# A change to a kernel

A Trainium2 kernel in Tile for eight cores. Each change is traced through the code before it is run; then its result is given, and at the end why.

## The inputs

From the reference program:

~~~python
D_MODEL = 1024
BATCH = 1
SEQ = 256
DEPTH = 2
CHUNK = 64
PLE_DIM = 256
N_MIXERS = 2
N_LAYERS_A = (DEPTH + 1) // 2
N_LAYERS_B = DEPTH // 2
EPS = 1e-6
GMLP_BLOCK = 128
GMLP_DIM = 2 * D_MODEL
GMLP_GROUPS = 8
GMLP_GROUP_DIM = GMLP_DIM // GMLP_GROUPS
MLSTM_INNER = 2 * D_MODEL
MLSTM_HEADS = 8
MLSTM_HEAD_DIM = MLSTM_INNER // MLSTM_HEADS
MLSTM_CONV = 4
QKV_BLOCK = 4
QKV_NBLK = MLSTM_INNER // QKV_BLOCK
D_FF = 2816
N_EXPERTS = 8
TOP_K = 2
kernel_name = 'hybrid_gmlp_mlstm_moe_streaming'
~~~

The reference program's inputs, by name, type and shape, before any split over the cores:

~~~text
x: bfloat16 [1, 256, 1024]
p: bfloat16 [2, 1, 256, 256]
norm_mix: bfloat16 [2, 1024]
norm_ffn: bfloat16 [2, 1024]
norm_ple: bfloat16 [2, 1024]
norm_final: bfloat16 [1024]
ga_w_in: bfloat16 [1, 1024, 4096]
ga_ln_g: bfloat16 [1, 2048]
ga_ln_b: bfloat16 [1, 2048]
ga_w_s: bfloat16 [1, 8, 128, 128]
ga_b_s: bfloat16 [1, 8, 128]
ga_w_out: bfloat16 [1, 2048, 1024]
mb_w_in: bfloat16 [1, 1024, 4096]
mb_conv_w: bfloat16 [1, 4, 2048]
mb_conv_b: bfloat16 [1, 2048]
mb_wq: bfloat16 [1, 512, 4, 4]
mb_wk: bfloat16 [1, 512, 4, 4]
mb_wv: bfloat16 [1, 512, 4, 4]
mb_w_gate: bfloat16 [1, 6144, 16]
mb_b_gate: bfloat16 [1, 16]
mb_norm_g: bfloat16 [1, 2048]
mb_skip: bfloat16 [1, 2048]
mb_w_out: bfloat16 [1, 2048, 1024]
fd_w_gate: bfloat16 [1, 1024, 2816]
fd_w_up: bfloat16 [1, 1024, 2816]
fd_w_down: bfloat16 [1, 2816, 1024]
fe_router: bfloat16 [1, 1024, 8]
fe_w_gate: bfloat16 [1, 8, 1024, 2816]
fe_w_up: bfloat16 [1, 8, 1024, 2816]
fe_w_down: bfloat16 [1, 8, 2816, 1024]
ple_w_proj: bfloat16 [2, 256, 1024]
ple_w_gate: bfloat16 [2, 1024, 1024]
~~~

## The kernel

This version passes the check below. Parts that the changes do not touch are left out, as marked.

~~~python
import concourse.bass as bass
from concourse import mybir
C8 = ("core_a", "core_b", "hbm")
GROUPS = [list(range(8))]
BF = mybir.dt.bfloat16
F32 = mybir.dt.float32
I32 = mybir.dt.int32
ALU = mybir.AluOpType
ACT = mybir.ActivationFunctionType
AX = mybir.AxisListType
EPS = 1e-6
CAP = 128
PBYTES = 46 * 1024
REGIONS = {
    "a": "x_tok h_tok x_oc vg uT ctb vh gT gtmp0 gtmp1 lbf bsf onf rsw lbr bsr ws wT aT sg0 sg1 vst vsr p_tok t1_0 t1_1",
    "b": "szT zt sxT xcT qT kT va xmT gpart grecv fe lf zer Bc ar Mr mrow enm W PT hn oT o10 o11 dj",
    "c": "hs y esg0 esg1 eat0 eat1 xgf htb hb hrt sel selw swT rtf x5t x6 yout iota lgr",
}
def input_shard_spec():
    return {
        "norm_ffn": (None, C8),
        "norm_ple": (None, C8),
# ... lines 23 to 43 left out
        "ple_w_proj": (None, None, C8),
        "ple_w_gate": (None, None, C8),
    }
def kernel(tc, ins, outs):
    nc = tc.nc
    V, A, P, T, S = nc.vector, nc.scalar, nc.gpsimd, nc.tensor, nc.sync
    out = outs[0]
    from contextlib import ExitStack
    with ExitStack() as st:
        wp = st.enter_context(tc.sbuf_pool(name="wp", bufs=1))
        sb = st.enter_context(tc.sbuf_pool(name="sb", bufs=1))
        pp = st.enter_context(tc.psum_pool(name="pp", bufs=8))
        def ps(shape, dt=F32):
            return pp.tile(shape, dt, name="ps", tag="ps")
        slots, cursor = {}, {"p": 0, "a": 0, "b": 0, "c": 0}
        region = {n: r for r, names in REGIONS.items() for n in names.split()}
        def sbt(shape, dt, name, tag=None):
            size = 2 if dt == BF else 4
            for d in shape[1:]:
                size *= d
            size = (size + 31) // 32 * 32
            key = tag or name
            if key not in slots:
                r = region.get(key, "p")
                slots[key] = (cursor[r] + (0 if r == "p" else PBYTES), size)
                cursor[r] += size
                assert r != "p" or cursor[r] <= PBYTES, cursor
            off, cap = slots[key]
            assert size <= cap, name
            return sb.tile(shape, dt, name=name, offset=off)
        def wtile(shape, off, name):
            return wp.tile(shape, BF, name=name, offset=off)
        pend = []
        def load(o, i):
            d = S.dma_start(out=o, in_=i)
            for g in pend:
                tc.add_manual_dep(
                    d.ins, g.ins.name,
                    mybir.DependencyInfo(mybir.DependencyClass.Sync, mybir.DependencyReason.DATA), reason="pace")
            return d
        def gate(inst):
            pend.clear()
            pend.append(inst)
        x_tok = sbt([128, 2, 1024], BF, "x_tok")
        for b in range(2):
            S.dma_start(out=x_tok[:, b], in_=ins["x"][0, b * 128:(b + 1) * 128, :])
        prA = sbt([10, 128], BF, "prA")
        A.dma_start(out=prA[0:8], in_=ins["norm_mix"][0].rearrange("(c f) -> c f", f=128))
        A.dma_start(out=prA[8:10], in_=ins["ga_ln_g"].rearrange("l (c f) -> (l c) f", f=128))
# ... lines 93 to 102 left out
        S.dma_start(out=lbr[:], in_=ins["ga_ln_b"][:, :])
        gout = wtile([128, 2, 1024], 8192, "gout")
        S.dma_start(out=gout[:], in_=ins["ga_w_out"][0].rearrange("(c p) f -> p c f", p=128))
        x_oc = sbt([128, 2, 128], BF, "x_oc")
        S.dma_start(out=x_oc[:], in_=ins["x"][0, :, bass.ds(pid * 128, 128)].rearrange("(b p) f -> p b f", p=128))
        fdg = wtile([128, 8, 352], 12288, "fdg")
        fdu = wtile([128, 8, 352], 17920, "fdu")
        fdd = wtile([128, 3, 1024], 23552, "fdd")
        S.dma_start(out=fdg[:], in_=ins["fd_w_gate"][0].rearrange("(c p) f -> p c f", p=128))
        ident = sbt([128, 128], BF, "ident")
        P.memset(ident[:], 0.0)
        P.affine_select(out=ident[:], in_=ident[:], pattern=[[-1, 128]], compare_op=ALU.not_equal,
                        fill=1.0, base=0, channel_multiplier=1)
        epst = sbt([128, 1], F32, "epst")
        V.memset(epst[:], EPS)
        warm = sbt([128, 1], F32, "warm")
        A.activation(out=warm[:], in_=epst[:], func=ACT.Sqrt)
        def preload(func):
            A.activation(out=warm[:], in_=epst[:], func=func)
        ones = sbt([128, 128], BF, "ones")
        V.memset(ones[:], 1.0)
        onesf = sbt([128, 128], F32, "onesf")
        V.memset(onesf[:], 1.0)
        wsrc = sbt([128, 256], BF, "wsrc")
        V.memset(wsrc[:], 0.0)
        def warm_pe(n):
            wps = ps([128, 256])
            for _ in range(n):
                T.matmul(wps[:], lhsT=ones[:], rhs=wsrc[:], start=True, stop=True)
        warm_pe(20)
        identf = sbt([128, 128], F32, "identf")
        P.tensor_copy(identf[:], ident[:])
        prB = sbt([20, 128], BF, "prB")
        NF, NP, NM1, CW, CB, NG, SK = 0, 2, 4, 5, 13, 15, 17
        for o, n, src in (
            (NF, 2, ins["norm_ffn"][:, :]),
            (NP, 2, ins["norm_ple"][:, :]),
            (CW, 8, ins["mb_conv_w"][0].rearrange("j (c f) -> (j c) f", f=128)),
            (CB, 2, ins["mb_conv_b"].rearrange("l (c f) -> (l c) f", f=128)),
            (NG, 2, ins["mb_norm_g"].rearrange("l (c f) -> (l c) f", f=128)),
            (SK, 2, ins["mb_skip"].rearrange("l (c f) -> (l c) f", f=128)),
        ):
            P.dma_start(out=prB[o:o + n], in_=src)
        S.dma_start(out=prB[NM1:NM1 + 1], in_=ins["norm_mix"][1:2, bass.ds(pid * 128, 128)])
        gfr = sbt([1, 128], BF, "gfr")
        P.dma_start(out=gfr[:], in_=ins["norm_final"].rearrange("(o f) -> o f", o=1))
        wq4 = sbt([128, 3, 2, 4], BF, "wq4")
        for i, nm in enumerate(("mb_wq", "mb_wk", "mb_wv")):
            P.dma_start(out=wq4[:, i], in_=ins[nm][0].rearrange("(c n) i j -> (n i) c j", c=2))
        bgc = sbt([16, 1], BF, "bgc")
        P.dma_start(out=bgc[:], in_=ins["mb_b_gate"].rearrange("o g -> g o"))
        rtb = sbt([128, 8], BF, "rtb")
        P.dma_start(out=rtb[:], in_=ins["fe_router"][0])
        def load_fd():
            load(fdu[:], ins["fd_w_up"][0].rearrange("(c p) f -> p c f", p=128))
            load(fdd[:, 0:2, :], ins["fd_w_down"][0, 0:256, :].rearrange("(c p) f -> p c f", p=128))
            load(fdd[0:96, 2, :], ins["fd_w_down"][0, 256:352, :])
        pw = [wtile([128, 8, 128], 41984 + l * 2560, f"pw{l}") for l in range(2)]
        pj = [wtile([128, 2, 128], 41984 + l * 2560 + 2048, f"pj{l}") for l in range(2)]
        p_tok = sbt([128, 2, 2, 256], BF, "p_tok")
        def load_ple():
            load(p_tok[:], ins["p"].rearrange("l o (b t) f -> t (l o b) f", b=2).rearrange("t (l b) f -> t l b f", l=2))
            for l in range(2):
                load(pj[l][:], ins["ple_w_proj"][l].rearrange("(c p) f -> p c f", p=128))
                load(pw[l][:], ins["ple_w_gate"][l].rearrange("(c p) f -> p c f", p=128))
        wgt = sbt([128, 3, 2, 16], BF, "wgt")
        min_ = wtile([128, 8, 2, 256], 29696, "min_")
        mout = wtile([128, 2, 1024], 37888, "mout")
        def load_mlstm():
            wgv = ins["mb_w_gate"][0].rearrange("(k r) g -> k r g", k=3)
            for k in range(3):
                load(wgt[:, k], wgv[k, bass.ds(pid * 256, 256), :].rearrange("(c p) g -> p c g", p=128))
            mv = ins["mb_w_in"][0].rearrange("(c p) f -> p c f", p=128)
            for xz in range(2):
                load(min_[:, :, xz, :], mv[:, :, bass.ds(pid * 256 + xz * 2048, 256)])
            load(mout[:], ins["mb_w_out"][0].rearrange("(c p) f -> p c f", p=128))
        NCH, NA = 11, 7
# ... lines 180 to 182 left out
        chunks = {}
        def load_piece(n):
            for _ in range(n):
                k = sum(len(c) for c in chunks.values())
                if k == 3 * NCH:
                    return
                j, i = divmod(k, 3)
                off = 47104 + j * 12288 if j < NA else (j - NA) * 12288 if j < NA + 3 else 47104 + (j - NA - 3) * 12288
                c = chunks.setdefault(j, [])
                if i < 2:
                    t = wtile([128, 8, 256], off + 4096 * i, f"e{i}_{j}")
                    load(t[:], (eg_v, eu_v)[i][:, :, j * 256:(j + 1) * 256])
                else:
                    t = wtile([128, 2, 1024], off + 8192, f"ed{j}")
                    load(t[:], ed_v[:, 2 * j:2 * j + 2, :])
                c.append(t)
        def rsqrt(o, i, scale=1.0, bias=None):
            A.activation(out=o, in_=i, func=ACT.Sqrt, scale=scale, bias=epst[:] if bias is None else bias)
            V.reciprocal(o, o)
        nt = sbt([128, 4], I32, "nt")
        na = sbt([128, 4], F32, "na")
        nb = sbt([128, 4], F32, "nb")
        def newton_rsqrt(y, v, n):
            t, a, b = nt[:, 0:n], na[:, 0:n], nb[:, 0:n]
            V.tensor_scalar(out=t, in0=v.bitcast(I32), scalar1=1, scalar2=None, op0=ALU.logical_shift_right)
            V.tensor_scalar(out=y.bitcast(I32), in0=t, scalar1=-1.0, scalar2=1597463007.0, op0=ALU.mult, op1=ALU.add)
            for _ in range(3):
                V.tensor_tensor(out=a, in0=y, in1=y, op=ALU.mult)
                V.scalar_tensor_tensor(out=b, in0=a, scalar=-0.5, in1=v, op0=ALU.mult, op1=ALU.mult)
                V.scalar_tensor_tensor(out=y, in0=b, scalar=1.5, in1=y, op0=ALU.add, op1=ALU.mult)
        def exchange(send, x):
            recv = sbt([128, 8, 256], BF, "recv")
            xr = ps([128, 256])
            T.matmul(xr[:], lhsT=identf[:], rhs=x[:], start=True, stop=False)
            with tc.collective(replica_groups=GROUPS, shared_outs=[recv[:]], sems=1) as cc:
                inc = cc.remote_dma_broadcast_einops(recv[:], send[:], remote_sem=cc.sems[0], rearrange="R p S t -> S p R t")
                w = cc.wait_inc(cc.sems[0], inc, acquire=[recv[:]])
            for r in range(8):
                T.matmul(xr[:], lhsT=ident[:], rhs=recv[:, r], start=False, stop=r == 7)
            return xr, w
        def proj_exchange(w, a, x):
            send = sbt([128, 8, 256], BF, "send")
            n = len(a)
            for q in range(4):
                po = ps([128, 2, 256])
                for m in (2 * q, 2 * q + 1):
                    for k in range(n):
                        T.matmul(po[:, m % 2], lhsT=w[k][:, m * 128:(m + 1) * 128], rhs=a[k], start=k == 0, stop=k == n - 1)
                if q % 2:
                    A.activation(out=send[:, 2 * q:2 * q + 2], in_=po[:], func=ACT.Copy)
                else:
                    V.tensor_copy(send[:, 2 * q:2 * q + 2], po[:])
            return exchange(send, x)
        def gather(h, hpat, hr, s, sr, spat):
            with tc.collective(replica_groups=GROUPS, shared_outs=[hr[:], sr[:]], sems=2) as cc:
                i0 = cc.remote_dma_broadcast_einops(hr[:], h[:], remote_sem=cc.sems[0], repeat=hpat)
                i1 = cc.remote_dma_broadcast_einops(sr[:], s[:], remote_sem=cc.sems[1], repeat=spat)
                w0 = cc.wait_inc(cc.sems[0], i0, acquire=[hr[:]])
                cc.wait_inc(cc.sems[1], i1, acquire=[sr[:]])
            return w0
        def sumsq(x_ps):
            sq = sbt([128, 256], BF, "sq")
            A.activation(out=sq[:], in_=x_ps[:], func=ACT.Square)
            s_ps = ps([128, 2])
            for b in range(2):
                T.matmul(s_ps[:, b:b + 1], lhsT=sq[:, b * 128:(b + 1) * 128], rhs=ones[:, 0:1], start=True, stop=True)
            return s_ps
        def norm_gather(x_ps, gcol, name):
            xg = sbt([128, 256], BF, "xg")
            V.tensor_scalar(out=xg[:], in0=x_ps[:], scalar1=gcol, scalar2=None, op0=ALU.mult)
            s_ps = sumsq(x_ps)
            sp = sbt([128, 2], F32, "sp")
            V.tensor_copy(sp[:], s_ps[:])
            x = sbt([128, 256], F32, name, tag="x" + str(int(name[1]) % 2))
            A.activation(out=x[:], in_=x_ps[:], func=ACT.Copy)
            hr = sbt([128, 8, 256], BF, "hr", tag="hT")
            sr = sbt([128, 8, 2], F32, "sr")
            w = gather(xg, "R p t -> S p R t", hr, sp, sr, "R p b -> S p R b")
            return x, hr, sr, w
        def rstd_of(sr):
            v = sbt([128, 2], F32, "rv")
            V.tensor_reduce(out=v[:], in_=sr[:].rearrange("p r b -> p b r"), axis=AX.X, op=ALU.add)
            V.tensor_scalar(out=v[:], in0=v[:], scalar1=1.0 / 1024, scalar2=EPS, op0=ALU.mult, op1=ALU.add)
            r = sbt([128, 2], F32, "rstd")
            newton_rsqrt(r[:], v[:], 2)
            return r
        def row_of(r):
            rb = sbt([128, 2, 128], F32, "rb")
            r_ps = ps([128, 256])
            for b in range(2):
                V.tensor_scalar(out=rb[:, b], in0=onesf[:], scalar1=r[:, b:b + 1], scalar2=None, op0=ALU.mult)
                T.matmul(r_ps[:, b * 128:(b + 1) * 128], lhsT=rb[:, b], rhs=identf[:], start=True, stop=True)
            row = sbt([128, 256], F32, "row")
            A.activation(out=row[:], in_=r_ps[:], func=ACT.Copy)
            return row
        pa_ps = ps([128, 10], BF)
        T.transpose(pa_ps[:], prA[:], ident[0:10, 0:10])
        pa = sbt([128, 10], F32, "pa")
        V.tensor_copy(pa[:], pa_ps[:])
        h_tok = sbt([128, 2, 1024], BF, "h_tok")
        ss = sbt([128, 2], F32, "ss")
        A.activation(out=h_tok[:, 0], in_=x_tok[:, 0], func=ACT.Square, accum_out=ss[:, 0:1])
        V.scalar_tensor_tensor(out=h_tok[:, 1], in0=x_tok[:, 1], scalar=1.0, in1=x_tok[:, 1], op0=ALU.mult,
                               op1=ALU.mult, accum_out=ss[:, 1:2])
        rs0 = sbt([128, 2], F32, "rs0")
        hT = sbt([128, 8, 256], BF, "hT")
        tps = [ps([128, 4, 256], BF) for _ in range(2)]
        for b in range(2):
            rsqrt(rs0[:, b:b + 1], ss[:, b:b + 1], 1.0 / 1024)
            V.tensor_scalar(out=h_tok[:, b], in0=x_tok[:, b], scalar1=rs0[:, b:b + 1], scalar2=None, op0=ALU.mult)
            for c in range(8):
                T.transpose(tps[c // 4][:, c % 4, b * 128:(b + 1) * 128], h_tok[:, b, c * 128:(c + 1) * 128], ident[:])
        preload(ACT.Gelu)
        for c in range(8):
            if c % 2:
                A.activation(out=hT[:, c], in_=tps[c // 4][:, c % 4], func=ACT.Copy, scale=pa[:, c:c + 1])
            else:
                V.tensor_scalar(out=hT[:, c], in0=tps[c // 4][:, c % 4], scalar1=pa[:, c:c + 1], scalar2=None, op0=ALU.mult)
        v_ps = [ps([128, 256]) for _ in range(2)]
        vg = sbt([128, 2, 256], F32, "vg")
        vst = sbt([128, 2, 6], F32, "vst")
        for b in range(2):
            for k in range(8):
                T.matmul(v_ps[b][:], lhsT=hT[:, k, b * 128:(b + 1) * 128], rhs=gin[:, k, 1, :], start=k == 0, stop=k == 7)
            A.activation(out=vg[:, b], in_=v_ps[b][:], func=ACT.Gelu)
            V.bn_stats(out=vst[:, b], in_=vg[:, b])
        vsr = sbt([128, 8, 2, 6], F32, "vsr")
        with tc.collective(replica_groups=GROUPS, shared_outs=[vsr[:]], sems=1) as cc:
            inc = cc.remote_dma_broadcast_einops(vsr[:], vst[:], remote_sem=cc.sems[0], repeat="R p b f -> S p R b f")
            w = cc.wait_inc(cc.sems[0], inc, acquire=[vsr[:]])
        gate(w)
        load_fd()
        u_ps = [ps([128, 256]) for _ in range(2)]
        uT = sbt([128, 2, 256], F32, "uT")
        for ct in range(2):
            for k in range(8):
                T.matmul(u_ps[ct][:], lhsT=gin[:, k, 0, ct * 128:(ct + 1) * 128], rhs=hT[:, k, :], start=k == 0, stop=k == 7)
            A.activation(out=uT[:, ct], in_=u_ps[ct][:], func=ACT.Gelu)
        preload(ACT.Silu)
        x0 = sbt([128, 256], F32, "x0")
        xo_ps = ps([128, 256], BF)
        for b in range(2):
            T.transpose(xo_ps[:, b * 128:(b + 1) * 128], x_oc[:, b], ident[:])
        V.tensor_copy(x0[:], xo_ps[:])
        wT = sbt([128, 128], BF, "wT")
        w_ps = ps([128, 128], BF)
        T.transpose(w_ps[:], ws[:], ident[:])
        V.tensor_copy(wT[:], w_ps[:])
        V.memset(wT[64:128, 0:64], 0.0)
        r_ps = ps([1, 128])
        T.matmul(r_ps[:], lhsT=ones[:, 0:1], rhs=wT[:], start=True, stop=True)
        rsw = sbt([1, 128], F32, "rsw")
        V.tensor_copy(rsw[:], r_ps[:])
        lbf = sbt([1, 256], F32, "lbf")
        P.tensor_copy(lbf[:], lbr[:])
        bsf = sbt([1, 128], F32, "bsf")
        P.tensor_copy(bsf[:], bsr[:])
        ct_ps = ps([128, 2, 128])
        for ct in range(2):
            T.matmul(ct_ps[:, ct], lhsT=lbf[:, ct * 128:(ct + 1) * 128], rhs=rsw[:], start=True, stop=False)
            T.matmul(ct_ps[:, ct], lhsT=onesf[0:1, :], rhs=bsf[:], start=False, stop=True)
        ctb = sbt([128, 2, 128], F32, "ctb")
        V.tensor_copy(ctb[:], ct_ps[:])
        vh = sbt([128, 2, 256], BF, "vh")
        mv2 = sbt([128, 2, 2], F32, "mv2")
        vrv = sbt([128, 2], F32, "vrv")
        vrs = sbt([128, 2], F32, "vrs")
        for b in range(2):
            V.bn_aggr(out=mv2[:, b], in_=vsr[:, :, b, :])
        V.tensor_scalar(out=vrv[:], in0=mv2[:, :, 1], scalar1=EPS, scalar2=None, op0=ALU.add)
        newton_rsqrt(vrs[:], vrv[:], 2)
        for b in range(2):
            V.tensor_scalar(out=vh[:, b], in0=vg[:, b], scalar1=mv2[:, b, 0:1], scalar2=vrs[:, b:b + 1],
                            op0=ALU.subtract, op1=ALU.mult)
        gT = sbt([128, 2, 256], BF, "gT")
        for ct in range(2):
            mx = ps([128, 2, 128])
            for b in range(2):
                T.matmul(mx[:, b], lhsT=vh[:, b, ct * 128:(ct + 1) * 128], rhs=wT[:], start=True, stop=True)
            tmp = sbt([128, 2, 128], F32, f"gtmp{ct}")
            V.scalar_tensor_tensor(out=tmp[:], in0=mx[:], scalar=pa[:, 8 + ct:9 + ct],
                                   in1=ctb[:, ct].unsqueeze(1).broadcast_to([128, 2, 128]), op0=ALU.mult, op1=ALU.add)
            V.tensor_tensor(out=gT[:, ct], in0=tmp[:].rearrange("p b t -> p (b t)"), in1=uT[:, ct], op=ALU.mult)
        pb_ps = ps([128, 20], BF)
        T.transpose(pb_ps[:, 0:19], prB[0:19], ident[0:19, 0:19])
        pb = sbt([128, 20], F32, "pb")
        A.activation(out=pb[:, 0:19], in_=pb_ps[:, 0:19], func=ACT.Copy)
        def col(i):
            return pb[:, i:i + 1]
        x_ps, w = proj_exchange([gout[:, 0], gout[:, 1]], [gT[:, 0], gT[:, 1]], x0)
        gate(w)
        load_ple()
        x1, hr, sr, w = norm_gather(x_ps, col(NF), "x1")
        gate(w)
        load_mlstm()
        load_piece(3)
        row = None
        FT = [(0, 128), (128, 128), (256, 96)]
        aT = sbt([128, 3, 256], BF, "aT")
        for m, (f0, fn) in enumerate(FT):
            g_ps = ps([128, 2, 256])
            for i, wt in enumerate((fdg, fdu)):
                for k in range(8):
                    T.matmul(g_ps[0:fn, i], lhsT=wt[:, k, f0:f0 + fn], rhs=hr[:, k, :], start=k == 0, stop=k == 7)
            if row is None:
                row = row_of(rstd_of(sr))
            t1 = sbt([128, 256], F32, f"t1_{m % 2}")
            V.tensor_tensor(out=t1[0:fn], in0=g_ps[0:fn, 0], in1=row[0:fn], op=ALU.mult)
            sg = sbt([128, 256], F32, f"sg{m % 2}")
            A.activation(out=sg[0:fn], in_=t1[0:fn], func=ACT.Silu)
            P.tensor_tensor(out=sg[0:fn], in0=sg[0:fn], in1=row[0:fn], op=ALU.mult)
            V.tensor_tensor(out=aT[0:fn, m], in0=sg[0:fn], in1=g_ps[0:fn, 1], op=ALU.mult)
        x_ps, w = proj_exchange([fdd[0:fn, m] for m, (f0, fn) in enumerate(FT)],
                                [aT[0:fn, m] for m, (f0, fn) in enumerate(FT)], x1)
        gate(w)
        load_piece(1)
        x2, hr, sr, w = norm_gather(x_ps, col(NP), "x2")
        gate(w)
        load_piece(2)
        pT = sbt([128, 2, 2, 256], BF, "pT")
        for l in range(2):
            for c in range(2):
                pt2 = ps([128, 2, 128], BF)
                for b in range(2):
                    T.transpose(pt2[:, b], p_tok[:, l, b, c * 128:(c + 1) * 128], ident[:])
                A.activation(out=pT[:, l, c].rearrange("p (b t) -> p b t", b=2), in_=pt2[:], func=ACT.Copy)
        emb = []
        for l in range(2):
            e_ps = ps([128, 2, 128])
            for b in range(2):
                for k in range(2):
                    T.matmul(e_ps[:, b], lhsT=pT[:, l, k, b * 128:(b + 1) * 128], rhs=pj[l][:, k], start=k == 0, stop=k == 1)
            e = sbt([128, 2, 128], F32, f"emb{l}")
            A.activation(out=e[:], in_=e_ps[:], func=ACT.Copy, scale=0.5)
            emb.append(e)
        def ple(l, hr, sr, dt):
            g_ps = ps([128, 2, 128])
            for b in range(2):
                for k in range(8):
                    T.matmul(g_ps[:, b], lhsT=hr[:, k, b * 128:(b + 1) * 128], rhs=pw[l][:, k], start=k == 0, stop=k == 7)
            r = rstd_of(sr)
            rh = sbt([128, 2], F32, "rh")
            V.tensor_scalar(out=rh[:], in0=r[:], scalar1=0.5, scalar2=None, op0=ALU.mult)
            th = sbt([128, 2, 128], F32, "th")
            t2 = sbt([128, 2, 128], dt, f"t2_{l}")
            for b in range(2):
                A.activation(out=th[:, b], in_=g_ps[:, b], func=ACT.Tanh, scale=rh[:, b:b + 1])
            V.scalar_tensor_tensor(out=t2[:].rearrange("p b c -> p (b c)"), in0=th[:].rearrange("p b c -> p (b c)"), scalar=1.0,
                                   in1=emb[l][:].rearrange("p b c -> p (b c)"), op0=ALU.add, op1=ALU.mult)
            return t2
        x_ps = ps([128, 256])
        T.matmul(x_ps[:], lhsT=identf[:], rhs=x2[:], start=True, stop=False)
        t2 = ple(0, hr, sr, BF)
        for b in range(2):
            T.matmul(x_ps[:, b * 128:(b + 1) * 128], lhsT=t2[:, b], rhs=ident[:], start=False, stop=b == 1)
        x3, hr, sr, w = norm_gather(x_ps, col(NM1), "x3")
        gate(w)
        load_piece(3)
        blk = sbt([128, 32], BF, "blk")
        V.memset(blk[:], 1.0)
        P.affine_select(out=blk[:], in_=blk[:], pattern=[[-4, 32]], compare_op=ALU.is_ge, fill=0.0, base=0,
                        channel_multiplier=1)
        P.affine_select(out=blk[:], in_=blk[:], pattern=[[4, 32]], compare_op=ALU.is_ge, fill=0.0, base=3,
                        channel_multiplier=-1)
        cmask = sbt([128, 256], F32, "cmask")
        P.memset(cmask[:], 0.0)
        P.affine_select(out=cmask[:], in_=cmask[:], pattern=[[1, 256]], compare_op=ALU.is_ge, fill=-1e30, base=0,
                        channel_multiplier=-1)
        bd = sbt([128, 3, 2, 32, 4], BF, "bd")
        for i in range(3):
            for ct in range(2):
                P.tensor_tensor(out=bd[:, i, ct], in0=wq4[:, i, ct].unsqueeze(1).broadcast_to([128, 32, 4]),
                                in1=blk[:].unsqueeze(2).broadcast_to([128, 32, 4]), op=ALU.mult)
        def bdm(i, ct):
            return bd[:, i, ct].rearrange("p n j -> p (n j)")
        bdT = sbt([128, 6, 128], BF, "bdT")
        for i in range(3):
            t_ps = ps([128, 2, 128], BF)
            for ct in range(2):
                T.transpose(t_ps[:, ct], bdm(i, ct), ident[:])
            V.tensor_copy(bdT[:, 2 * i:2 * i + 2], t_ps[:])
        G_ps = ps([128, 2, 2, 16])
        for ct in range(2):
            T.matmul(G_ps[:, 0, ct], lhsT=bdT[:, 0 + ct], rhs=wgt[:, 0, ct], start=True, stop=False)
            T.matmul(G_ps[:, 0, ct], lhsT=bdT[:, 2 + ct], rhs=wgt[:, 1, ct], start=False, stop=True)
            T.matmul(G_ps[:, 1, ct], lhsT=bdT[:, 4 + ct], rhs=wgt[:, 2, ct], start=True, stop=True)
        Gw = sbt([128, 2, 2, 16], BF, "Gw")
        V.tensor_copy(Gw[:], G_ps[:])
        bq = sbt([128, 2, 128], BF, "bq")
        V.tensor_scalar(out=bq[:], in0=bd[:, 0].rearrange("p c n j -> p c (n j)"), scalar1=1.0 / 16, scalar2=None, op0=ALU.mult)
        dg = sbt([128, 4, 2, 128], BF, "dg")
        for j in range(4):
            for ct in range(2):
                P.tensor_scalar(out=dg[:, j, ct], in0=ident[:], scalar1=col(CW + 2 * j + ct), scalar2=None, op0=ALU.mult)
        b8 = sbt([16, 1], F32, "b8")
        V.tensor_scalar(out=b8[:], in0=bgc[:], scalar1=0.125, scalar2=None, op0=ALU.mult)
        xmT = sbt([128, 2, 260], BF, "xmT")
        V.memset(xmT[:, :, 0:4], 0.0)
        szT = sbt([128, 2, 256], F32, "szT")
        m_pss = []
        for ct in range(2):
            m_ps = ps([128, 256])
            m_pss.append(m_ps)
            for k in range(8):
                T.matmul(m_ps[:], lhsT=min_[:, k, 0, ct * 128:(ct + 1) * 128], rhs=hr[:, k, :], start=k == 0, stop=k == 7)
            if ct == 0:
                row = row_of(rstd_of(sr))
        for ct in range(2):
            V.tensor_tensor(out=xmT[:, ct, 4:260], in0=m_pss[ct][:], in1=row[:], op=ALU.mult)
        xcT = sbt([128, 2, 256], BF, "xcT")
        for ct in range(2):
            c_ps = ps([128, 256])
            for j in range(4):
                T.matmul(c_ps[:], lhsT=dg[:, j, ct], rhs=xmT[:, ct, 1 + j:257 + j], start=j == 0, stop=j == 3)
            A.activation(out=xcT[:, ct], in_=c_ps[:], func=ACT.Silu, bias=col(CB + ct))
        ga_ps = ps([16, 256])
        for ct in range(2):
            T.matmul(ga_ps[:], lhsT=Gw[:, 0, ct], rhs=xcT[:, ct], start=ct == 0, stop=False)
            T.matmul(ga_ps[:], lhsT=Gw[:, 1, ct], rhs=xmT[:, ct, 4:260], start=False, stop=ct == 1)
        gpart = sbt([16, 256], F32, "gpart")
        V.tensor_scalar(out=gpart[:], in0=ga_ps[:], scalar1=b8[:], scalar2=None, op0=ALU.add)
        grecv = sbt([8, 2, 256], F32, "grecv")
        with tc.collective(replica_groups=GROUPS, shared_outs=[grecv[:]], sems=1) as cc:
            inc = cc.remote_dma_broadcast_einops(grecv[:], gpart[:], remote_sem=cc.sems[0], rearrange="R (g S) f -> S R g f")
            w = cc.wait_inc(cc.sems[0], inc, acquire=[grecv[:]])
        gate(w)
        load_piece(5)
        zt = sbt([128, 256], F32, "zt")
        for ct in range(2):
            z_ps = ps([128, 256])
            for k in range(8):
                T.matmul(z_ps[:], lhsT=min_[:, k, 1, ct * 128:(ct + 1) * 128], rhs=hr[:, k, :], start=k == 0, stop=k == 7)
            V.tensor_tensor(out=zt[:], in0=z_ps[:], in1=row[:], op=ALU.mult)
            A.activation(out=szT[:, ct], in_=zt[:], func=ACT.Tanh, scale=0.5)
            P.tensor_scalar(out=szT[:, ct], in0=szT[:, ct], scalar1=0.5, scalar2=0.5, op0=ALU.mult, op1=ALU.add)
        preload(ACT.Exp)
        sxT = sbt([128, 2, 256], F32, "sxT")
        qT = sbt([128, 2, 256], BF, "qT")
        kT = sbt([128, 2, 256], BF, "kT")
        for ct in range(2):
            P.tensor_scalar(out=sxT[:, ct], in0=xcT[:, ct], scalar1=col(SK + ct), scalar2=None, op0=ALU.mult)
            q_ps = ps([128, 2, 256])
            T.matmul(q_ps[:, 0], lhsT=bq[:, ct], rhs=xcT[:, ct], start=True, stop=True)
            T.matmul(q_ps[:, 1], lhsT=bdm(1, ct), rhs=xcT[:, ct], start=True, stop=True)
            A.activation(out=qT[:, ct], in_=q_ps[:, 0], func=ACT.Copy)
            V.tensor_copy(kT[:, ct], q_ps[:, 1])
        va = sbt([128, 2, 257], BF, "va")
        V.memset(va[:, :, 256:257], 1.0)
        for j in range(2):
            vv = ps([128, 256])
            for ct in range(2):
                T.matmul(vv[:, ct * 128:(ct + 1) * 128], lhsT=xmT[:, ct, 4 + j * 128:4 + (j + 1) * 128], rhs=bdm(2, ct),
                         start=True, stop=True)
            A.activation(out=va[:, j, 0:256], in_=vv[:], func=ACT.Copy)
        sT = [ps([128, 256]) for _ in range(2)]
        for j in range(2):
            for ct in range(2):
                T.matmul(sT[j][:, j * 128:], lhsT=kT[:, ct, j * 128:(j + 1) * 128], rhs=qT[:, ct, j * 128:], start=ct == 0, stop=ct == 1)
        gg = ps([128, 2, 256])
        T.matmul(gg[:].rearrange("p g t -> p (g t)"), lhsT=onesf[0:8, :], rhs=grecv[:].rearrange("p g t -> p (g t)"), start=True, stop=True)
        fe = sbt([128, 256], F32, "fe")
        A.activation(out=fe[:], in_=gg[:, 1], func=ACT.Abs)
        A.activation(out=fe[:], in_=fe[:], func=ACT.Exp, scale=-1.0)
        A.activation(out=fe[:], in_=fe[:], func=ACT.Ln, bias=1.0)
        preload(ACT.Exp)
        lf = sbt([128, 256], F32, "lf")
        V.scalar_tensor_tensor(out=lf[:], in0=gg[:, 1], scalar=0.0, in1=fe[:], op0=ALU.min, op1=ALU.subtract)
# ... lines 550 to 552 left out
        V.tensor_tensor_scan(out=Bc[:], data0=lf[:], data1=zer[:], initial=0.0, op0=ALU.add, op1=ALU.add)
        ar = sbt([128, 256], F32, "ar")
        V.tensor_tensor(out=ar[:], in0=gg[:, 0], in1=Bc[:], op=ALU.subtract)
        Mr = sbt([128, 256], F32, "Mr")
        V.tensor_tensor_scan(out=Mr[:], data0=ar[:], data1=zer[:], initial=0.0, op0=ALU.max, op1=ALU.max)
        mrow = sbt([128, 256], F32, "mrow")
        P.tensor_tensor(out=mrow[:], in0=Bc[:], in1=Mr[:], op=ALU.add)
# ... lines 560 to 563 left out
        PT = sbt([128, 2, 256], BF, "PT")
        W = sbt([128, 2, 256], F32, "W")
        for j in range(2):
            V.scalar_tensor_tensor(out=dj[:], in0=ar[:, j * 128:(j + 1) * 128], scalar=1.0, in1=identf[:], op0=ALU.mult,
                                   op1=ALU.mult, accum_out=acol[:, j:j + 1])
            n = 256 - j * 128
            V.tensor_tensor(out=W[:, j, j * 128:], in0=cmask[:, 0:n], in1=Mr[:, j * 128:], op=ALU.subtract)
            A.activation(out=W[:, j, j * 128:], in_=W[:, j, j * 128:], func=ACT.Exp, bias=acol[:, j:j + 1])
            V.tensor_tensor(out=PT[:, j, j * 128:], in0=sT[j][:, j * 128:], in1=W[:, j, j * 128:], op=ALU.mult)
        A.activation(out=enm[:], in_=mrow[:], func=ACT.Exp, scale=-1.0)
        preload(ACT.Sqrt)
        for j in range(2):
            V.scalar_tensor_tensor(out=dj[:], in0=enm[:, j * 128:(j + 1) * 128], scalar=1.0, in1=identf[:], op0=ALU.mult,
# ... lines 577 to 581 left out
        for i in range(2):
# ... lines 583 to 589 left out
            V.tensor_tensor(out=d, in0=d, in1=n_ps[:, 256:257], op=ALU.max)
            V.tensor_scalar(out=d, in0=d, scalar1=d, scalar2=EPS, op0=ALU.mult, op1=ALU.mult)
            rsqrt(d, d, 1.0, nmv[:, i, 1:2])
            V.tensor_scalar(out=hn[:, i], in0=n_ps[:, 0:256], scalar1=nmv[:, i, 0:1], scalar2=d, op0=ALU.subtract, op1=ALU.mult)
        oT = sbt([128, 2, 256], BF, "oT")
        for ct in range(2):
            hT_ps = ps([128, 256], BF)
            for i in range(2):
                T.transpose(hT_ps[:, i * 128:(i + 1) * 128], hn[:, i, ct * 128:(ct + 1) * 128], ident[:])
            o1 = sbt([128, 256], F32, f"o1{ct}")
            V.scalar_tensor_tensor(out=o1[:], in0=hT_ps[:], scalar=col(NG + ct), in1=sxT[:, ct], op0=ALU.mult, op1=ALU.add)
            V.tensor_tensor(out=oT[:, ct], in0=o1[:], in1=szT[:, ct], op=ALU.mult)
        preload(ACT.Silu)
        x_ps, w = proj_exchange([mout[:, 0], mout[:, 1]], [oT[:, 0], oT[:, 1]], x3)
        gate(w)
        load_piece(1)
        rtf = sbt([128, 8], F32, "rtf")
        P.tensor_copy(rtf[:], rtb[:])
        xgf = sbt([128, 256], F32, "xgf")
        V.tensor_scalar(out=xgf[:], in0=x_ps[:], scalar1=col(NF + 1), scalar2=None, op0=ALU.mult)
        hb = sbt([128, 256], BF, "hb")
        A.activation(out=hb[:], in_=x_ps[:], func=ACT.Copy, scale=col(NF + 1))
        sq = sbt([128, 256], BF, "sq")
        A.activation(out=sq[:], in_=x_ps[:], func=ACT.Square)
# ... lines 614 to 626 left out
        A.activation(out=x4[:], in_=x_ps[:], func=ACT.Copy)
# ... lines 628 to 634 left out
        P.affine_select(out=big[:], in_=big[:], pattern=[[1, 8], [-1, 8]], compare_op=ALU.not_equal, fill=1.0, base=0,
                        channel_multiplier=0)
# ... lines 637 to 639 left out
        P.affine_select(out=triu[:], in_=ones[:], pattern=[[1, 128]], compare_op=ALU.is_gt, fill=0.0, base=0,
                        channel_multiplier=-1)
# ... lines 642 to 644 left out
        V.tensor_reduce(out=ls[:].rearrange("p e b -> p (e b)"), in_=lgr[:].rearrange("p r f -> p f r"), axis=AX.X, op=ALU.add)
# ... lines 646 to 649 left out
        V.tensor_tensor(out=lo8[:], in0=ls[:, 0:8, :], in1=oh[:].unsqueeze(2).broadcast_to([128, 8, 2]), op=ALU.mult)
        lo = sbt([128, 2], F32, "lo")
        V.tensor_reduce(out=lo[:], in_=lo8[:].rearrange("p e b -> p b e"), axis=AX.X, op=ALU.add)
        mkf = sbt([128, 2], F32, "mkf")
        mk = sbt([128, 2], BF, "mk")
        V.tensor_tensor(out=mk[:], in0=lo[:], in1=top[:, :, 1], op=ALU.is_ge)
        V.tensor_tensor(out=mkf[:], in0=lo[:], in1=top[:, :, 1], op=ALU.is_ge)
# ... lines 657 to 675 left out
        V.tensor_scalar(out=rv[:], in0=ls[:, 8], scalar1=1.0 / 1024, scalar2=EPS, op0=ALU.mult, op1=ALU.add)
# ... lines 677 to 726 left out
        A.activation(out=y[:, 0:512], in_=y_ps[0][:], func=ACT.Copy)
        V.tensor_copy(y[:, 512:], y_ps[1][:])
        x_ps, w = proj_exchange([y[:]], [swT[:]], x4)
        x5, hr, sr, w = norm_gather(x_ps, col(NP + 1), "x5")
# ... lines 731 to 734 left out
        A.activation(out=x5t[:], in_=x5_ps[:], func=ACT.Copy)
# ... lines 736 to 738 left out
        V.tensor_tensor(out=x6[:], in0=x5t[:], in1=t2[:], op=ALU.add)
        x6g = sbt([128, 2, 128], BF, "x6g")
        V.tensor_tensor(out=x6g[:], in0=x6[:], in1=gfb[:].unsqueeze(1).broadcast_to([128, 2, 128]), op=ALU.mult)
# ... lines 742 to 749 left out
        V.tensor_reduce(out=v6[:], in_=s6r[:].rearrange("p r b -> p b r"), axis=AX.X, op=ALU.add)
# ... lines 751 to 753 left out
        V.tensor_scalar(out=yo[:, 0], in0=yr[:, :, 0], scalar1=r6[:, 0:1], scalar2=None, op0=ALU.mult)
        S.dma_start(out=out[0, 0:128, :], in_=yo[:, 0].rearrange("p r f -> p (r f)"))
        A.activation(out=yo[:, 1], in_=yr[:, :, 1], func=ACT.Copy, scale=r6[:, 1:2])
        S.dma_start(out=out[0, 128:256, :], in_=yo[:, 1].rearrange("p r f -> p (r f)"))
~~~

## The check

Each version is built for the chip and then run in the instruction-level simulator with its race detector on. The run must end, and the outputs must be finite and agree with the reference within bounds. A version can fail by a data race, a semaphore race, a deadlock, NaN or inf, wrong values, a read of memory that it has not written, or a refusal by the build. The simulator fills memory that was never written with NaN and refuses most reads of bytes that still belong to an earlier tile. Tile gives a tile its slot at its first write; tiles of one tag take their slots in the order in which the code first writes them, while other ready work may be reordered; a deadlock over slots is found when the kernel is built.

## Change 1, to the kernel above

~~~diff
--- before.py
+++ after.py
@@ -50,6 +50,7 @@
     out = outs[0]
     from contextlib import ExitStack
     with ExitStack() as st:
+        st.enter_context(tc.manual_schedule(engines={mybir.EngineType.PE, mybir.EngineType.Activation, mybir.EngineType.DVE}))
         wp = st.enter_context(tc.sbuf_pool(name="wp", bufs=1))
         sb = st.enter_context(tc.sbuf_pool(name="sb", bufs=1))
         pp = st.enter_context(tc.psum_pool(name="pp", bufs=8))
@@ -109,27 +110,27 @@
         fdu = wtile([128, 8, 352], 17920, "fdu")
         fdd = wtile([128, 3, 1024], 23552, "fdd")
         S.dma_start(out=fdg[:], in_=ins["fd_w_gate"][0].rearrange("(c p) f -> p c f", p=128))
+        epst = sbt([128, 1], F32, "epst")
+        V.memset(epst[:], EPS)
+        wsrc = sbt([128, 512], BF, "wsrc")
+        V.memset(wsrc[:], 0.0)
+        ones = sbt([128, 128], BF, "ones")
+        V.memset(ones[:], 1.0)
+        onesf = sbt([128, 128], F32, "onesf")
+        V.memset(onesf[:], 1.0)
         ident = sbt([128, 128], BF, "ident")
         P.memset(ident[:], 0.0)
         P.affine_select(out=ident[:], in_=ident[:], pattern=[[-1, 128]], compare_op=ALU.not_equal,
                         fill=1.0, base=0, channel_multiplier=1)
-        epst = sbt([128, 1], F32, "epst")
-        V.memset(epst[:], EPS)
         warm = sbt([128, 1], F32, "warm")
-        A.activation(out=warm[:], in_=epst[:], func=ACT.Sqrt)
         def preload(func):
             A.activation(out=warm[:], in_=epst[:], func=func)
-        ones = sbt([128, 128], BF, "ones")
-        V.memset(ones[:], 1.0)
-        onesf = sbt([128, 128], F32, "onesf")
-        V.memset(onesf[:], 1.0)
-        wsrc = sbt([128, 256], BF, "wsrc")
-        V.memset(wsrc[:], 0.0)
-        def warm_pe(n):
-            wps = ps([128, 256])
+        def busy_pe(n):
+            wps = ps([128, 512])
             for _ in range(n):
                 T.matmul(wps[:], lhsT=ones[:], rhs=wsrc[:], start=True, stop=True)
-        warm_pe(20)
+        preload(ACT.Sqrt)
+        busy_pe(9)
         identf = sbt([128, 128], F32, "identf")
         P.tensor_copy(identf[:], ident[:])
         prB = sbt([20, 128], BF, "prB")
@@ -206,7 +207,7 @@
             t, a, b = nt[:, 0:n], na[:, 0:n], nb[:, 0:n]
             V.tensor_scalar(out=t, in0=v.bitcast(I32), scalar1=1, scalar2=None, op0=ALU.logical_shift_right)
             V.tensor_scalar(out=y.bitcast(I32), in0=t, scalar1=-1.0, scalar2=1597463007.0, op0=ALU.mult, op1=ALU.add)
-            for _ in range(3):
+            for _ in range(2):
                 V.tensor_tensor(out=a, in0=y, in1=y, op=ALU.mult)
                 V.scalar_tensor_tensor(out=b, in0=a, scalar=-0.5, in1=v, op0=ALU.mult, op1=ALU.mult)
                 V.scalar_tensor_tensor(out=y, in0=b, scalar=1.5, in1=y, op0=ALU.add, op1=ALU.mult)
@@ -272,32 +273,32 @@
             for b in range(2):
                 V.tensor_scalar(out=rb[:, b], in0=onesf[:], scalar1=r[:, b:b + 1], scalar2=None, op0=ALU.mult)
                 T.matmul(r_ps[:, b * 128:(b + 1) * 128], lhsT=rb[:, b], rhs=identf[:], start=True, stop=True)
-            row = sbt([128, 256], F32, "row")
-            A.activation(out=row[:], in_=r_ps[:], func=ACT.Copy)
-            return row
+            return r_ps
         pa_ps = ps([128, 10], BF)
         T.transpose(pa_ps[:], prA[:], ident[0:10, 0:10])
         pa = sbt([128, 10], F32, "pa")
-        V.tensor_copy(pa[:], pa_ps[:])
         h_tok = sbt([128, 2, 1024], BF, "h_tok")
         ss = sbt([128, 2], F32, "ss")
+        rs0 = sbt([128, 2], F32, "rs0")
+        hT = sbt([128, 8, 256], BF, "hT")
+        tps = [[ps([128, 4, 128], BF) for _ in range(2)] for _ in range(2)]
         A.activation(out=h_tok[:, 0], in_=x_tok[:, 0], func=ACT.Square, accum_out=ss[:, 0:1])
+        V.tensor_copy(pa[:], pa_ps[:])
         V.scalar_tensor_tensor(out=h_tok[:, 1], in0=x_tok[:, 1], scalar=1.0, in1=x_tok[:, 1], op0=ALU.mult,
                                op1=ALU.mult, accum_out=ss[:, 1:2])
-        rs0 = sbt([128, 2], F32, "rs0")
-        hT = sbt([128, 8, 256], BF, "hT")
-        tps = [ps([128, 4, 256], BF) for _ in range(2)]
         for b in range(2):
             rsqrt(rs0[:, b:b + 1], ss[:, b:b + 1], 1.0 / 1024)
             V.tensor_scalar(out=h_tok[:, b], in0=x_tok[:, b], scalar1=rs0[:, b:b + 1], scalar2=None, op0=ALU.mult)
+        preload(ACT.Gelu)
+        for b in range(2):
             for c in range(8):
-                T.transpose(tps[c // 4][:, c % 4, b * 128:(b + 1) * 128], h_tok[:, b, c * 128:(c + 1) * 128], ident[:])
-        preload(ACT.Gelu)
-        for c in range(8):
-            if c % 2:
-                A.activation(out=hT[:, c], in_=tps[c // 4][:, c % 4], func=ACT.Copy, scale=pa[:, c:c + 1])
-            else:
-                V.tensor_scalar(out=hT[:, c], in0=tps[c // 4][:, c % 4], scalar1=pa[:, c:c + 1], scalar2=None, op0=ALU.mult)
+                T.transpose(tps[b][c // 4][:, c % 4], h_tok[:, b, c * 128:(c + 1) * 128], ident[:])
+            for c in range(8):
+                o = hT[:, c, b * 128:(b + 1) * 128]
+                if c % 2:
+                    A.activation(out=o, in_=tps[b][c // 4][:, c % 4], func=ACT.Copy, scale=pa[:, c:c + 1])
+                else:
+                    V.tensor_scalar(out=o, in0=tps[b][c // 4][:, c % 4], scalar1=pa[:, c:c + 1], scalar2=None, op0=ALU.mult)
         v_ps = [ps([128, 256]) for _ in range(2)]
         vg = sbt([128, 2, 256], F32, "vg")
         vst = sbt([128, 2, 6], F32, "vst")
@@ -312,6 +313,7 @@
             w = cc.wait_inc(cc.sems[0], inc, acquire=[vsr[:]])
         gate(w)
         load_fd()
+        load_ple()
         u_ps = [ps([128, 256]) for _ in range(2)]
         uT = sbt([128, 2, 256], F32, "uT")
         for ct in range(2):
@@ -343,6 +345,37 @@
             T.matmul(ct_ps[:, ct], lhsT=onesf[0:1, :], rhs=bsf[:], start=False, stop=True)
         ctb = sbt([128, 2, 128], F32, "ctb")
         V.tensor_copy(ctb[:], ct_ps[:])
+        pb_ps = ps([128, 20], BF)
+        T.transpose(pb_ps[:, 0:19], prB[0:19], ident[0:19, 0:19])
+        pb = sbt([128, 20], F32, "pb")
+        V.tensor_copy(pb[:, 0:19], pb_ps[:, 0:19])
+        def col(i):
+            return pb[:, i:i + 1]
+        blk = sbt([128, 32], BF, "blk")
+        V.memset(blk[:], 1.0)
+        P.affine_select(out=blk[:], in_=blk[:], pattern=[[-4, 32]], compare_op=ALU.is_ge, fill=0.0, base=0,
+                        channel_multiplier=1)
+        P.affine_select(out=blk[:], in_=blk[:], pattern=[[4, 32]], compare_op=ALU.is_ge, fill=0.0, base=3,
+                        channel_multiplier=-1)
+        cmask = sbt([128, 256], F32, "cmask")
+        P.memset(cmask[:], 0.0)
+        P.affine_select(out=cmask[:], in_=cmask[:], pattern=[[1, 256]], compare_op=ALU.is_ge, fill=-1e30, base=0,
+                        channel_multiplier=-1)
+        bd = sbt([128, 3, 2, 32, 4], BF, "bd")
+        for i in range(3):
+            for ct in range(2):
+                P.tensor_tensor(out=bd[:, i, ct], in0=wq4[:, i, ct].unsqueeze(1).broadcast_to([128, 32, 4]),
+                                in1=blk[:].unsqueeze(2).broadcast_to([128, 32, 4]), op=ALU.mult)
+        def bdm(i, ct):
+            return bd[:, i, ct].rearrange("p n j -> p (n j)")
+        bq = sbt([128, 2, 128], BF, "bq")
+        V.tensor_scalar(out=bq[:], in0=bd[:, 0].rearrange("p c n j -> p c (n j)"), scalar1=1.0 / 16, scalar2=None, op0=ALU.mult)
+        dg = sbt([128, 4, 2, 128], BF, "dg")
+        for j in range(4):
+            for ct in range(2):
+                V.tensor_scalar(out=dg[:, j, ct], in0=ident[:], scalar1=col(CW + 2 * j + ct), scalar2=None, op0=ALU.mult)
+        b8 = sbt([16, 1], F32, "b8")
+        V.tensor_scalar(out=b8[:], in0=bgc[:], scalar1=0.125, scalar2=None, op0=ALU.mult)
         vh = sbt([128, 2, 256], BF, "vh")
         mv2 = sbt([128, 2, 2], F32, "mv2")
         vrv = sbt([128, 2], F32, "vrv")
@@ -363,16 +396,24 @@
             V.scalar_tensor_tensor(out=tmp[:], in0=mx[:], scalar=pa[:, 8 + ct:9 + ct],
                                    in1=ctb[:, ct].unsqueeze(1).broadcast_to([128, 2, 128]), op0=ALU.mult, op1=ALU.add)
             V.tensor_tensor(out=gT[:, ct], in0=tmp[:].rearrange("p b t -> p (b t)"), in1=uT[:, ct], op=ALU.mult)
-        pb_ps = ps([128, 20], BF)
-        T.transpose(pb_ps[:, 0:19], prB[0:19], ident[0:19, 0:19])
-        pb = sbt([128, 20], F32, "pb")
-        A.activation(out=pb[:, 0:19], in_=pb_ps[:, 0:19], func=ACT.Copy)
-        def col(i):
-            return pb[:, i:i + 1]
         x_ps, w = proj_exchange([gout[:, 0], gout[:, 1]], [gT[:, 0], gT[:, 1]], x0)
-        gate(w)
-        load_ple()
         x1, hr, sr, w = norm_gather(x_ps, col(NF), "x1")
+        pT = sbt([128, 2, 2, 256], BF, "pT")
+        for l in range(2):
+            for c in range(2):
+                pt2 = ps([128, 2, 128], BF)
+                for b in range(2):
+                    T.transpose(pt2[:, b], p_tok[:, l, b, c * 128:(c + 1) * 128], ident[:])
+                A.activation(out=pT[:, l, c].rearrange("p (b t) -> p b t", b=2), in_=pt2[:], func=ACT.Copy)
+        emb = []
+        for l in range(2):
+            e_ps = ps([128, 2, 128])
+            for b in range(2):
+                for k in range(2):
+                    T.matmul(e_ps[:, b], lhsT=pT[:, l, k, b * 128:(b + 1) * 128], rhs=pj[l][:, k], start=k == 0, stop=k == 1)
+            e = sbt([128, 2, 128], F32, f"emb{l}")
+            A.activation(out=e[:], in_=e_ps[:], func=ACT.Copy, scale=0.5)
+            emb.append(e)
         gate(w)
         load_mlstm()
         load_piece(3)
@@ -390,7 +431,7 @@
             V.tensor_tensor(out=t1[0:fn], in0=g_ps[0:fn, 0], in1=row[0:fn], op=ALU.mult)
             sg = sbt([128, 256], F32, f"sg{m % 2}")
             A.activation(out=sg[0:fn], in_=t1[0:fn], func=ACT.Silu)
-            P.tensor_tensor(out=sg[0:fn], in0=sg[0:fn], in1=row[0:fn], op=ALU.mult)
+            V.tensor_tensor(out=sg[0:fn], in0=sg[0:fn], in1=row[0:fn], op=ALU.mult)
             V.tensor_tensor(out=aT[0:fn, m], in0=sg[0:fn], in1=g_ps[0:fn, 1], op=ALU.mult)
         x_ps, w = proj_exchange([fdd[0:fn, m] for m, (f0, fn) in enumerate(FT)],
                                 [aT[0:fn, m] for m, (f0, fn) in enumerate(FT)], x1)
@@ -399,22 +440,6 @@
         x2, hr, sr, w = norm_gather(x_ps, col(NP), "x2")
         gate(w)
         load_piece(2)
-        pT = sbt([128, 2, 2, 256], BF, "pT")
-        for l in range(2):
-            for c in range(2):
-                pt2 = ps([128, 2, 128], BF)
-                for b in range(2):
-                    T.transpose(pt2[:, b], p_tok[:, l, b, c * 128:(c + 1) * 128], ident[:])
-                A.activation(out=pT[:, l, c].rearrange("p (b t) -> p b t", b=2), in_=pt2[:], func=ACT.Copy)
-        emb = []
-        for l in range(2):
-            e_ps = ps([128, 2, 128])
-            for b in range(2):
-                for k in range(2):
-                    T.matmul(e_ps[:, b], lhsT=pT[:, l, k, b * 128:(b + 1) * 128], rhs=pj[l][:, k], start=k == 0, stop=k == 1)
-            e = sbt([128, 2, 128], F32, f"emb{l}")
-            A.activation(out=e[:], in_=e_ps[:], func=ACT.Copy, scale=0.5)
-            emb.append(e)
         def ple(l, hr, sr, dt):
             g_ps = ps([128, 2, 128])
             for b in range(2):
@@ -435,26 +460,6 @@
         t2 = ple(0, hr, sr, BF)
         for b in range(2):
             T.matmul(x_ps[:, b * 128:(b + 1) * 128], lhsT=t2[:, b], rhs=ident[:], start=False, stop=b == 1)
-        x3, hr, sr, w = norm_gather(x_ps, col(NM1), "x3")
-        gate(w)
-        load_piece(3)
-        blk = sbt([128, 32], BF, "blk")
-        V.memset(blk[:], 1.0)
-        P.affine_select(out=blk[:], in_=blk[:], pattern=[[-4, 32]], compare_op=ALU.is_ge, fill=0.0, base=0,
-                        channel_multiplier=1)
-        P.affine_select(out=blk[:], in_=blk[:], pattern=[[4, 32]], compare_op=ALU.is_ge, fill=0.0, base=3,
-                        channel_multiplier=-1)
-        cmask = sbt([128, 256], F32, "cmask")
-        P.memset(cmask[:], 0.0)
-        P.affine_select(out=cmask[:], in_=cmask[:], pattern=[[1, 256]], compare_op=ALU.is_ge, fill=-1e30, base=0,
-                        channel_multiplier=-1)
-        bd = sbt([128, 3, 2, 32, 4], BF, "bd")
-        for i in range(3):
-            for ct in range(2):
-                P.tensor_tensor(out=bd[:, i, ct], in0=wq4[:, i, ct].unsqueeze(1).broadcast_to([128, 32, 4]),
-                                in1=blk[:].unsqueeze(2).broadcast_to([128, 32, 4]), op=ALU.mult)
-        def bdm(i, ct):
-            return bd[:, i, ct].rearrange("p n j -> p (n j)")
         bdT = sbt([128, 6, 128], BF, "bdT")
         for i in range(3):
             t_ps = ps([128, 2, 128], BF)
@@ -468,14 +473,9 @@
             T.matmul(G_ps[:, 1, ct], lhsT=bdT[:, 4 + ct], rhs=wgt[:, 2, ct], start=True, stop=True)
         Gw = sbt([128, 2, 2, 16], BF, "Gw")
         V.tensor_copy(Gw[:], G_ps[:])
-        bq = sbt([128, 2, 128], BF, "bq")
-        V.tensor_scalar(out=bq[:], in0=bd[:, 0].rearrange("p c n j -> p c (n j)"), scalar1=1.0 / 16, scalar2=None, op0=ALU.mult)
-        dg = sbt([128, 4, 2, 128], BF, "dg")
-        for j in range(4):
-            for ct in range(2):
-                P.tensor_scalar(out=dg[:, j, ct], in0=ident[:], scalar1=col(CW + 2 * j + ct), scalar2=None, op0=ALU.mult)
-        b8 = sbt([16, 1], F32, "b8")
-        V.tensor_scalar(out=b8[:], in0=bgc[:], scalar1=0.125, scalar2=None, op0=ALU.mult)
+        x3, hr, sr, w = norm_gather(x_ps, col(NM1), "x3")
+        gate(w)
+        load_piece(3)
         xmT = sbt([128, 2, 260], BF, "xmT")
         V.memset(xmT[:, :, 0:4], 0.0)
         szT = sbt([128, 2, 256], F32, "szT")
~~~

### Trace

1. The hunks, in the diff's order.
 - `tc.manual_schedule` for PE, Activation and DVE fixes those engines to written order.
 - `epst`, `wsrc`, `ones` and `onesf` move up. `wsrc` grows to [128, 512]. `warm_pe(20)` becomes `busy_pe(9)` on a [128, 512] `ps` tile.
 - `newton_rsqrt` goes from 3 to 2 rounds.
 - `row_of` loses the SBUF tile `row` and returns `r_ps`, a PSUM tile.
 - The first norm uses four [128, 4, 128] `tps` tiles. The `hT` copies become per block, and `preload(ACT.Gelu)` moves ahead of the transposes.
 - `load_ple()` moves up behind `load_fd()`.
 - `pb`, `col`, `blk`, `cmask`, `bd`, `bq`, `dg` and `b8` move up. `dg` and the `pb` copy go to Vector.
 - `pT` and `emb` move behind the first `norm_gather`.
 - The `sg` times `row` product moves from Pool to Vector.
 - `bdT`, `G_ps` and `Gw` come before the third `norm_gather`.

2. Can written order on three engines make a cycle over the eight `ps` slots?
 - At the start come `wps` (no reader), `pa_ps`, four `tps` and two `v_ps`, which is eight tiles in all. `wps` ends with its ninth matmul, and `pa_ps` ends at `V.tensor_copy(pa[:], pa_ps[:])`.
 - That copy stands before every `hT` copy on Vector. Its only inputs are the transpose of `prA` and `ident`, both earlier.
 - `u_ps[0]` therefore needs a slot whose readers all stand earlier in the text.
 - In the middle, `proj_exchange` has four `po` and one `xr`, and each `po` is drained within its trip.
 - During the mLSTM, the two `m_pss`, `row`, `c_ps`, `ga_ps` and `z_ps` come to six even if none were released early.
 - Written order is thus a feasible execution for the printed lines, and no slot waits on a later instruction.

3. Does the new start order tie ACT, DVE and PE in a knot?
 - ACT runs the Sqrt preload, Square into `ss[:, 0:1]`, Sqrt for b=0, Sqrt for b=1, then the Gelu preload.
 - DVE runs the `pa` copy, the `scalar_tensor_tensor` into `ss[:, 1:2]`, then reciprocal and scale for each b.
 - Sqrt for b=1 needs the DVE sum, which needs only `x_tok`. The reciprocals need the Sqrt before them. PE then transposes `h_tok[:, b]`.
 - All edges point forward in the text, so there is no knot.

4. Are the `hT` bytes all written?
 - For b=0, c=0 goes to columns 0 to 127 on Vector, c=1 on ACT, and c=7 on ACT. For b=1 the same happens on columns 128 to 255.
 - Sixteen writes cover [8, 256]. Each `tps[b][c // 4]` holds 4 × 128 × 2 = 1024 bytes, inside one bank. The transposes have unit step and even runs, so each element lands at its own address.

5. Is the larger dummy matmul legal? 512 fp32 columns are 2048 bytes, exactly one bank. `ones` and `wsrc` are written by the memsets above it.
 - Space: `wsrc` gains 512 bytes per partition and the vanished `row` slot frees 1024, so the "p" region does not grow from these.

6. Are the moved setup reads written first?
 - `pb` comes from `prB[0:19]`, whose rows come from loads earlier in the text (rows 0 to 18, with NM1 = 4 from the Sync queue).
 - `bd` reads `wq4`, loaded earlier, and `blk`, set by Vector and cut by Pool just above. `dg` reads `ident` and `col`, now defined above it. `b8` reads `bgc`.
 - `bq` on Vector waits for `bd` on Pool, which waits on a load and on `blk` only.
 - Nothing is read before its producer.

7. Are `p_tok`, `pj` and `pw` still valid when read earlier?
 - `load_ple()` now follows `gate(w)` of the `vsr` collective. `pT` and `emb` are written after the first `norm_gather`, and their reads wait on those loads.
 - `p_tok` lies in region "a". Region "b" tiles such as `xmT` come later, so the earlier read shortens the overlap question.
 - `Gw` reads `wgt`, loaded by `load_mlstm()` under the gate of the first `norm_gather`, long before.
 - The `load_piece` calls keep their order and counts: 3, 1, 2, 3, 5, 1 in the printed part.

8. Does dropping one Newton round hurt? The shift start has a relative error near 3.4e-2. One round leaves about 1.7e-3 and two leave about 5e-6. bf16 steps are near 4e-3, so the drop is invisible.

9. Who reads the object that `row_of` now returns? `r_ps = ps([128, 256])` is in PSUM, and `return r_ps` hands it to four uses.
 - The `sg` product has `in0=sg` in SBUF and `in1=row` in PSUM. Moving it to Vector is needed, since Pool has no PSUM port. One PSUM input is legal.
 - `V.tensor_tensor(out=t1[0:fn], in0=g_ps[0:fn, 0], in1=row[0:fn], op=ALU.mult)`: `g_ps = ps([128, 2, 256])` is also PSUM, so both tensor inputs come from PSUM.
 - `V.tensor_tensor(out=xmT[:, ct, 4:260], in0=m_pss[ct][:], in1=row[:], op=ALU.mult)`: `m_ps` is PSUM, so both are again.
 - `V.tensor_tensor(out=zt[:], in0=z_ps[:], in1=row[:], op=ALU.mult)`: both are again.

10. Is a two-PSUM-input Vector instruction sound? The Trainium skill's PSUM page allows a VectorE instruction at most one tensor input from PSUM. It says that with two, the second is read as zeros and no error is raised. Pointer scalars are excepted, but `row` is a full [fn, 256] tensor input. Before the change the ACT copy into the SBUF `row` kept each of these at one PSUM input.

11. What follows in numbers?
 - First trip, m=0, fn=128: `t1` = `g_ps` × 0 = 0. Silu(0) = 0, `sg` = 0, and `aT[0:128, 0]` = 0. Trip m=1 is the same, and m=2 does so on 96 partitions.
 - `proj_exchange` then adds zeros, and `xr` equals `x1`, so the whole dense feed-forward term is lost.
 - Later `xmT[:, ct, 4:260]` = 0, so the convolution sees only its bias, and v from `bdm(2, ct)` is 0. `zt` = 0 makes `szT` = 0.5.
 - Zeros times finite values stay finite up to there. The later variance has EPS times the squared `d` added before its root, as far as the printed `rsqrt(d, d, ...)` and the line above it show.
 - The output is therefore finite, lacks the dense feed-forward branch and has a wrong mLSTM branch.

12. Could bank access collide on `row`? Tile serialises two engines on one bank of a tensor, and two live tiles never share a bank. `r_ps` is held until its last read by `zt`, within the count of step 2. That part closes.

13. Weighing. Slots, order, moved producers and Newton precision all close. The one fault is on every schedule: three multiplications whose two tensor inputs are both in PSUM, first met at `t1`. By the stated chip rule the second reads as zeros silently, so wrong values are the forecast. A builder check refusing the operand pair is the next possibility. A simulator that does not model the rule would let it pass. Lines 628 to 749 are partly left out and are not relied on.

Verdict before the run: it gives wrong values (chance of passing: 30 in 100).

### Result

The version was refused by the build.

~~~text
AssertionError: tensor_tensor: in0 and in1 cannot both be in PSUM; an instruction reads at most one non-scalar input from PSUM (copy one to SBUF first)
~~~

## Trying a fix

Steps 9 and 10 name this fault; the message's `in0` and `in1` are `g_ps` and `row` at `t1`. A repair must hand every reader an SBUF `row`, so mending `return r_ps` also cures the `xmT` and `zt` products; tag `rb` adds no slot.

~~~diff
--- before.py
+++ after.py
@@ -274,5 +274,7 @@
                 V.tensor_scalar(out=rb[:, b], in0=onesf[:], scalar1=r[:, b:b + 1], scalar2=None, op0=ALU.mult)
                 T.matmul(r_ps[:, b * 128:(b + 1) * 128], lhsT=rb[:, b], rhs=identf[:], start=True, stop=True)
-            return r_ps
+            row = sbt([128, 256], F32, "row", tag="rb")
+            A.activation(out=row[:], in_=r_ps[:], func=ACT.Copy)
+            return row
         pa_ps = ps([128, 10], BF)
         T.transpose(pa_ps[:], prA[:], ident[0:10, 0:10])
~~~

The products `t1`, `xmT` and `zt` each keep one PSUM input, and the `sg` product has none. Both `rb` and `row` take 1024 bytes, and the copy follows the two matmuls that read `rb`, so the shared bytes pass forward in written order. The next `rb` waits for readers of the old `row`, all earlier. The chief risk is a second fault, likely in left-out lines under the fixed order, that the refusal hid. Chance of passing: 81 in 100.

The patched version passed the check.

The run confirms that the patch cures the fault; the patched version was not run on a chip. The text before the patch says that a repair "must hand every reader an SBUF `row`". That is too strong: copying `g_ps`, `m_ps` and `z_ps` to SBUF would also leave one PSUM input each, and the `sg` product was legal. Given up are the direct PSUM reads and a slot separate from `rb`, whose next write waits for the readers of `row`.

## Why change 1 failed

A `tensor_tensor` may read at most one non-scalar input from PSUM. The rule comes from the build's assertion, and the Trainium skill's PSUM page states the same limit for VectorE. Before the change, `A.activation(out=row[:], in_=r_ps[:], func=ACT.Copy)` put the row into SBUF first, which left one PSUM input in each of the three calls.

On a chip. The build refuses this version, so no program exists and nothing reaches a chip.

The trace in hindsight. Steps 9 and 10 found the cause. The error is in steps 11 and 13. Step 11 went on to compute "`t1` = `g_ps` × 0 = 0" and its consequences, which presumes a program that runs; none was built, so those values were never produced. Step 13 ranked silent zeros first and a refusal second.

The unchecked assumption behind that ranking was that a limit on what the hardware may be given would more likely appear in the values than at the build. Both operands' memory spaces are fixed by `ps(...)` in the printed code, so they are known when the instruction is created. The check's own text lists a refusal by the build as a failure, and a refusal comes before any wrong value.

Step 6 says that the moved setup reads close. The patched version keeps all of them and passed, and no second fault showed.

Step 2 miscounts the mLSTM tiles. `c_ps` and `z_ps` are each made in two trips, so with two `m_pss`, `row` and `ga_ps` they come to eight with none released early, not six. Eight still fits `bufs=8`. The step also leaves out `q_ps`, `vv`, `sT`, `gg`, `n_ps` and `hT_ps`, which come later in the mLSTM, but the eight tiles have all had their last read in the text before `q_ps` is first written, and `q_ps` and `vv` theirs before `n_ps`, so the step's conclusion stands for the printed lines.

To carry over. When a helper that returned an SBUF copy is changed to return its PSUM tile, check the other tensor input of every Vector instruction that uses the result. If that is in PSUM too, expect the build to refuse it, since both memory spaces are known at build time. A Pool instruction that uses the result must move to another engine or read an SBUF copy, because Pool cannot access PSUM.
